# A change to a kernel

A Trainium2 kernel in Tile. Each change is traced through the code before it is run; then its result is given, and at the end why.

## The inputs

From the reference program:

~~~python
D_MODEL = 1024
BATCH = 1
SEQ = 256
DEPTH = 1
CHUNK = 64
D_MIX = 2 * D_MODEL
SSD_WIDTH = D_MIX // 2
SSD_HEAD_DIM = 64
SSD_HEADS = SSD_WIDTH // SSD_HEAD_DIM
SSD_GROUPS = 2
SSD_HPG = SSD_HEADS // SSD_GROUPS
SSD_STATE = 128
SSD_CONV = 4
SSD_CONV_CH = SSD_WIDTH + 2 * SSD_GROUPS * SSD_STATE
SC_WIDTH = D_MIX - SSD_WIDTH
SC_GROUP_DIM = 64
SC_GROUPS = SC_WIDTH // SC_GROUP_DIM
SC_CONV = 3
IN_COLS = SSD_WIDTH + SSD_CONV_CH + SSD_HEADS + 3 * SC_WIDTH
N_EXPERT_GROUPS = 4
EXPERTS_PER_GROUP = 8
N_EXPERTS = N_EXPERT_GROUPS * EXPERTS_PER_GROUP
TOP_K_IN_GROUP = 2
D_FF_EXPERT = D_MODEL // 2
EXPERT_BLOCK = 128
EPS = 1e-6
D_MIX_2 = D_MODEL
D_LRU = D_MIX_2 // 2
LRU_BLOCKS = 8
LRU_BLOCK = D_LRU // LRU_BLOCKS
CONV_WIDTH = 4
LRU_C = 8.0
GLA_HEADS = 4
GLA_DV = (D_MIX_2 - D_LRU) // GLA_HEADS
GLA_DK = GLA_DV // 2
GLA_K = GLA_HEADS * GLA_DK
GLA_V = GLA_HEADS * GLA_DV
GATE_RANK = 16
GATE_TAU = 16.0
D_FF = ((8 * D_MODEL // 3 + 255) // 256) * 256
def setup_inputs(seed=0):
    out = dict(first_inputs(seed))
    for name, value in second_inputs(seed + 1).items():
        if name != "x":
            out[name + "_2"] = value
    return out
def setup_inputs(seed=0):
    import zlib
    import numpy as np
    out = dict(_drawn_inputs(seed))
    spreads = {}
    factors = {'norm1_2': 2.931,
     'lru_ba_2': 42.729,
     'lru_bi_2': 33.63,
     'gla_b_alpha_2': 8.0,
     'gla_norm_2': 6.733,
     'norm2_2': 4.272,
     'final_norm_2': 7.755,
     'conv_b_2': 4.27}
    for name, (base, spread) in spreads.items():
        noise = np.random.default_rng([zlib.crc32(name.encode()), seed]).standard_normal(out[name].shape)
        drawn = base * np.exp(spread * noise) if base else spread * noise
        out[name] = __import__('jax').numpy.asarray(drawn.astype(out[name].dtype))
    for name, factor in factors.items():
        out[name] = (out[name] * factor).astype(out[name].dtype)
    return out
~~~

## The kernel

This version passes the check below. Parts that the changes do not touch are left out, as marked.

~~~python
from collections import deque
from contextlib import ExitStack
import concourse.bass as bass
import concourse.tile as tile
from concourse import mybir
from concourse._compat import with_exitstack
F32 = mybir.dt.float32
F32R = mybir.dt.float32r
I32 = mybir.dt.int32
BF16 = mybir.dt.bfloat16
AF = mybir.ActivationFunctionType
ALU = mybir.AluOpType
AX = mybir.AxisListType
PSUM = bass.MemoryType.PSUM
D = 1024
T = 256
NE = 32
CAP = 32
EPS = 1e-6
RING = 5
FAR = 1000
NF = 22
# ... lines 23 to 26 left out
class Rows:
# ... lines 28 to 30 left out
    def add(self, ap, count):
        self.items.append((self.n, count, ap))
# ... lines 33 to 35 left out
def kernel_body(ctx: ExitStack, tc: tile.TileContext, *aps, dbg=None, stage=9):
# ... lines 37 to 39 left out
    V, S, P, G = nc.vector, nc.scalar, nc.tensor, nc.gpsimd
# ... lines 41 to 43 left out
    const = ctx.enter_context(tc.tile_pool(name="const", bufs=1, reuse_waits="tile"))
    ring = ctx.enter_context(tc.tile_pool(name="ring", bufs=RING))
    split = ctx.enter_context(tc.tile_pool(name="split", bufs=1, reuse_waits="tile"))
    big = ctx.enter_context(tc.tile_pool(name="big", bufs=1, reuse_waits="tile"))
    ctx.enter_context(tc.manual_schedule())
    small = ctx.enter_context(tc.tile_pool(name="small", bufs=2))
    pa = ctx.enter_context(ExitStack())
    work = pa.enter_context(tc.tile_pool(name="pa", bufs=1, reuse_waits="tile"))
    x_in = A["x"].rearrange("o (a p) d -> p (o a) d", p=128)
    h = big.tile([128, 2, D], F32, name="h")
# ... lines 54 to 56 left out
    G.iota(iot, pattern=[[1, 128]], base=0, channel_multiplier=-1)
    ident = const.tile([128, 128], F32, name="ident")
    V.tensor_scalar(ident, iot, 0.0, None, op0=ALU.is_equal)
    identb = const.tile([128, 128], BF16, name="identb")
    V.tensor_scalar(identb, iot, 0.0, None, op0=ALU.is_equal)
    after = const.tile([128, 128], BF16, name="after")
    V.tensor_scalar(after, iot, 0.0, -1.0e30, op0=ALU.is_lt, op1=ALU.mult)
    strict = const.tile([128, 128], F32, name="strict")
    V.tensor_scalar(strict, iot, 0.0, None, op0=ALU.is_gt)
# ... lines 66 to 68 left out
    def gain_rows(nm, eng=None):
        t = big.tile([128, D], F32, name="gain", tag="gain", bufs=2)
        ap = A[nm]
        (eng or nc.sync).dma_start(t, bass.AP(tensor=ap.tensor, offset=ap.offset, ap=[[0, 128], [1, D]]))
# ... lines 73 to 107 left out
            return ring.tile(shape, F32, name="raw", tag="raw")
# ... lines 109 to 115 left out
    def raw_rows(ap, k0, n=4):
        t = raw_tile([128, 4, D])
# ... lines 118 to 137 left out
    G.iota(wfirst, pattern=[[-1, NE]], base=NE, channel_multiplier=0, allow_small_or_imprecise_dtypes=True)
    slots = const.tile([128, 128], F32, name="slots")
    G.iota(slots, pattern=[[1, 128]], base=-FAR, channel_multiplier=0, allow_small_or_imprecise_dtypes=True)
# ... lines 141 to 157 left out
    def rsqrt_of(v, y, tmp, steps=3):
        V.tensor_scalar(tmp.bitcast(I32), v.bitcast(I32), 1, None, op0=ALU.logical_shift_right)
        V.tensor_scalar(y.bitcast(I32), tmp.bitcast(I32), -1.0, MAGIC, op0=ALU.mult, op1=ALU.add)
        for _ in range(steps):
# ... lines 162 to 164 left out
    def token_rstd(src, scratch):
        ss = small.tile([128, 2], F32, name="ss")
        S.activation(scratch[:, 0, :], src[:, 0, :], AF.Square, accum_out=ss[:, 0:1])
        V.scalar_tensor_tensor(scratch[:, 1, :], src[:, 1, :], 1.0, src[:, 1, :], op0=ALU.mult, op1=ALU.mult,
                               accum_out=ss[:, 1:2])
        v = small.tile([128, 2], F32, name="v")
        V.tensor_scalar(v, ss, 1.0 / D, EPS, op0=ALU.mult, op1=ALU.add)
        y = small.tile([128, 2], F32, name="y")
        tmp = small.tile([128, 2], F32, name="tmp")
        rsqrt_of(v, y, tmp)
        return y
    def norm_rows(dst, src, gain):
        y = token_rstd(src, dst)
        for a in range(2):
            V.scalar_tensor_tensor(dst[:, a, :], src[:, a, :], y[:, a:a + 1], gain, op0=ALU.mult, op1=ALU.mult)
    HALF = [(a, n, slice(n * 512, (n + 1) * 512)) for a in range(2) for n in range(2)]
    def rstd_chain(v, y, t):
        V.tensor_scalar(t.bitcast(I32), v.bitcast(I32), 1, None, op0=ALU.logical_shift_right)
        V.tensor_scalar(y.bitcast(I32), t.bitcast(I32), -1.0, MAGIC, op0=ALU.mult, op1=ALU.add)
        V.tensor_scalar(v, v, -0.5, None, op0=ALU.mult)
        for _ in range(3):
            for a in range(2):
# ... lines 187 to 194 stand in the diff
                P.transpose(pt[:, kk, :], src[a][:, k * 128:(k + 1) * 128], ident)
            ks, ts = slice(4 * n, 4 * n + 4), slice(a * 128, (a + 1) * 128)
            S.activation(hi[:, ks, ts], pt, AF.Copy)
            V.tensor_tensor(lo[:, ks, ts], pt, hi[:, ks, ts].bitcast(F32), op=ALU.subtract)
    def across(y, dg):
        for a in range(2):
            V.tensor_scalar(dg[:, a, :], ident, y[:, a:a + 1], None, op0=ALU.mult)
# ... lines 202 to 207 stand in the diff
        lo = split.tile([128, 1024], F32R, name="lo", tag="lo", bufs=bufs)
        n = shape[0] * shape[1]
        hv = hi[:, :n].rearrange("p (a b) -> p a b", a=shape[0])
        lv = lo[:, :n].rearrange("p (a b) -> p a b", a=shape[0])
        S.activation(hv, src, AF.Copy)
        lo_on[0].tensor_tensor(lv, src, hv.bitcast(F32), op=ALU.subtract)
        return hv, lv
    def mm3(o, wh, wl, xh, xl, first, last):
        P.matmul(o, wh, xh, start=first, stop=False)
        P.matmul(o, wh, xl, start=False, stop=False)
        P.matmul(o, wl, xh, start=False, stop=last)
    due = {}
    cur = [0]
    def at(i, f, *args):
        due.setdefault(i, []).append((f, args))
    def later(n, f, *args):
        at(cur[0] + n, f, *args)
    pre = {}
    def at_pre(i, f, *args):
        pre.setdefault(i, []).append((f, args))
    def later_pre(n, f, *args):
        at_pre(cur[0] + n, f, *args)
    def run_units(units, ahead=2, ready=(), pool=lambda i: False):
        n = len(units)
        ready = list(ready)
        while len(ready) < min(ahead, n):
            ready.append(units[len(ready)][0]())
        prev = None
        for i in range(n):
            cur[0] = i
            lo_on[0] = G if pool(i + ahead) else V
            if len(ready) <= i + ahead < n:
                ready.append(units[i + ahead][0]())
            for f, args in pre.pop(i, []):
                f(*args)
            res = units[i][1](ready[i])
            ready[i] = None
            if prev:
                prev()
            for f, args in due.pop(i, []):
                f(*args)
            prev = (lambda f=units[i][2], r=res: f(r)) if units[i][2] else None
        lo_on[0] = V
        cur[0] = n
        if prev:
            prev()
        while due or pre:
            cur[0] = min([*due, *pre])
            for f, args in pre.pop(cur[0], []) + due.pop(cur[0], []):
                f(*args)
# ... lines 258 to 260 left out
    def softplus_parts(x, dst, u):
        S.activation(u, x, AF.Abs)
        S.activation(u, u, AF.Exp, scale=-1.0)
        for f in log1p_steps(u, dst):
            f()
    def conv_taps(dst, o, w, n):
        S.activation(dst, o, AF.Copy, scale=w(n - 1))
# ... lines 268 to 275 left out
    eloads.append((NE - 1, "d"))
    def load_expert():
        if eloads:
            e, m = eloads.popleft()
            t = EW[e, m] = raw_tile([128, 4, D] if m == "d" else [128, 8, 512])
            src = {"g": wg, "u": wu, "d": wd}[m][e].rearrange("(k p) c -> p k c", p=128)
            n = (4 if m == "d" else 8) // (4 if e == NE - 1 else 1)
            for k in range(0, t.shape[1], n):
                nc.sync.dma_start(t[:, k:k + n, :], src[:, k:k + n, :])
            if not eloads:
                more_raw(None, 0)
        elif skip:
            skip.pop()
# ... lines 289 to 292 left out
    R2 = {}
    loads2 = deque([("kq", 1024), ("lx", 0), ("v", 1536), ("lg", 512), ("g", 2048), (("wo", 0), 0), (("wo", 1), 0)])
    for c in range(11):
        loads2.append((("fi", c), 0))
        if c % 2 == 1:
            loads2.append((("fo", c // 2), 0))
    loads2.append((("fo", 5), 0))
    def load_next2():
        if loads2:
            nm, c0 = loads2.popleft()
            if nm[0] == "wo":
                R2[nm] = raw_rows(wo2, 4 * nm[1])
            elif nm[0] == "fo":
                R2[nm] = raw_rows(wfo, 4 * nm[1], min(4, NF - 4 * nm[1]))
            elif nm[0] == "fi":
                t = R2[nm] = raw_tile([128, 8, 2, 256])
                for i in range(2):
                    c0 = i * 128 * NF + nm[1] * 256
                    nc.sync.dma_start(t[:, :, i, :], wfi[:, c0:c0 + 256].rearrange("(k p) c -> p k c", p=128))
            elif nm == "kq":
                t = R2[nm] = raw_tile([128, 8, 512])
                for c in (256, 0):
                    nc.sync.dma_start(t[:, :, c:c + 256], wcols("w_in_2", c0 + c, 256))
            else:
                R2[nm] = raw_cols("w_in_2", c0)
# ... lines 318 to 321 left out
    hnh = work.tile([128, 8, T], F32R, name="hnh", tag="hnh")
    hnl = work.tile([128, 8, T], F32R, name="hnl", tag="hnl")
# ... lines 324 to 336 left out
    for _ in range(RING):
        load_next()
    with ExitStack() as pp:
        psp = pp.enter_context(tc.tile_pool(name="psA0", bufs=1, space=PSUM, reuse_waits="tile"))
        xn = work.tile([128, 2, D], F32, name="xn", tag="xdt")
        norm_rows(xn, h, gmix)
        to_channels([xn[:, a, :] for a in range(2)], lambda a, n: psp.tile([128, 4, 128], F32, name="tp", tag="tp", bufs=4), hnh, hnl)
    ps = psum_a.enter_context(tc.tile_pool(name="psA", bufs=1, space=PSUM, reuse_waits="tile"))
    sums = ps.tile([64, T], F32, name="sums")
    def col_unit(src, c0, after, m=128, tag="mm"):
# ... lines 347 to 353 stand in the diff
        return sp, mm, after
    dtx = work.tile([16, T], F32, name="dtx")
    ac = work.tile([16, T], F32, name="ac")
    ach = work.tile([64, T], F32R, name="ach")
    sel = work.tile([64, 16], F32R, name="sel")
    nega = work.tile([128, 16], F32, name="nega")
    tmaj = work.tile([128, 5, 16], F32, name="tmaj")
    ts32 = [work.tile([128, 2, 16], F32, name=f"ts{i}") for i in range(3)]
    V.memset(ach.bitcast(F32), 0.0)
    V.memset(sel.bitcast(F32), 0.0)
    for r in (0, 32):
        V.tensor_copy(sel[r:r + 16, :], ident[:16, :16])
    def turned(dst_shape, rows):
        n = rows.shape[0]
        pt = ps.tile(dst_shape, F32, name="tp", tag="tp")
# ... lines 369 to 371 left out
    def turned_back(tok, n):
        pt = ps.tile([16, T], F32, name="tp", tag="tp")
# ... lines 374 to 378 left out
    def dt_a():
        S.activation(nega, alog, AF.Exp)
        V.tensor_copy(ts32[0], turned([128, 2, 16], dtx))
        later(1, dt_b)
    def dt_b():
        softplus_parts(ts32[0], ts32[1], ts32[2])
        later(1, dt_c)
    def dt_c():
# ... lines 387 to 389 left out
        later(1, dt_d)
    def dt_d():
        pt = turned_back(ts32[2], 16)
        for b in range(2):
            s = slice(b * 128, (b + 1) * 128)
            V.tensor_tensor_scan(ac[:, s], ones[:16], pt[:, s], 0.0, op0=ALU.mult, op1=ALU.add)
        later(1, dt_e)
    def dt_e():
        S.activation(ach[0:16, :], ac, AF.Copy)
# ... lines 399 to 403 left out
    def turn_rows(rows, cols, r0, n):
        tr = ps.tile([128, 128], F32, name="tp", tag="tp")
        P.transpose(tr[:, :n], rows[r0:r0 + n, :], ident[r0:r0 + n, r0:r0 + n])
        V.tensor_copy(cols[:, r0:r0 + n], tr[:, :n])
    def after_xbc(dst, t):
        def f(o):
            acc = work.tile([128, T], F32, name="cacc", bufs=2)
            conv_taps(acc, o, lambda j: cols1[:, c_cw + 12 * j + t:c_cw + 12 * j + t + 1], 4)
            later(1, lambda: S.activation(dst, acc, AF.Silu, bias=cols1[:, c_cb + t:c_cb + t + 1]))
# ... lines 413 to 416 left out
    def do_cb(g):
        p = ps.tile([128, 384], F32, name="tp", tag="tp")
        P.matmul(p[:, 0:256], bc[:, g, 0:128], bc[:, 2 + g, :], start=True, stop=True)
        P.matmul(p[:, 256:384], bc[:, g, 128:256], bc[:, 2 + g, 128:256], start=True, stop=True)
        S.activation(cb[:, g, :], p, AF.Copy)
    xdt = {}
    def do_xdt(j):
        if j == 0:
            xdt["t"] = work.tile([128, 2, D], F32, name="xdt", tag="xdt")
        p = ps.tile([128, 2, 128], F32, name="tp", tag="tp")
# ... lines 427 to 433 left out
    def do_decay(j):
        e = work.tile([128, 2, 384], F32, name="ed", bufs=3)
        for i in range(2):
# ... lines 437 to 441 left out
            P.matmul(p[:, 0:128], identb, after, start=False, stop=False)
            P.matmul(p[:, 256:384], identb, after, start=False, stop=True)
            for b, r in enumerate((2, 4, 3)):
                s = slice(b * 128, (b + 1) * 128)
# ... lines 446 to 449 left out
    def do_y(j):
        e = E.pop(j)
        p = ps.tile([128, T], F32, name="yp", tag="yp")
        for i in range(2):
            c = slice(j * 128 + i * 64, j * 128 + (i + 1) * 64)
# ... lines 455 to 457 left out
    def do_ysq(j):
        sq = work.tile([128, T], F32, name="sq", bufs=3)
        S.activation(sq, xs[:, j, :], AF.Square)
# ... lines 461 to 465 left out
        later(1, sm)
    def after_z(j):
        def f(o):
# ... lines 469 to 471 left out
            later(1, do_ysq, j)
# ... lines 473 to 476 left out
    def rows_rstd(src, n, c, key):
        v = work.tile([16, T], F32, name="rr" + key)
        sst[key] = v
        S.activation(v[:n], src, AF.Copy, scale=1.0 / c)
        def mid():
            V.tensor_scalar(ts32[0][:, :, :n], turned([128, 2, 16], v[:n])[:, :, :n], EPS, None, op0=ALU.add)
            rsqrt_of(ts32[0][:, :, :n], ts32[1][:, :, :n], ts32[2][:, :, :n])
        def end():
            S.activation(v[:n], turned_back(ts32[1], n)[:n], AF.Copy)
        later(1, mid)
        later(2, end)
    def do_ssd_scale(g):
        p = ps.tile([128, T], F32, name="tp", tag="tp")
# ... lines 490 to 493 left out
    def make_selb():
        sst["selb"] = selb = work.tile([16, D], F32, name="selb", tag="bc")
        G.tensor_copy(selb.rearrange("p (h c) -> p h c", h=16),
# ... lines 497 to 506 left out
    def after_c(j):
        def f(o):
            if j % 4 == 0:
                scc["t"] = work.tile([128, 4, T], F32, name="scc", tag="scc")
            S.activation(scc["t"][:, j % 4, :], o, AF.Copy)
# ... lines 512 to 514 left out
    def after_v(j):
        def f(o):
            u = scc["t"][:, j % 4, :]
            V.tensor_tensor(u, u, o, op=ALU.mult)
            later(1, conv_taps, sc[:, j, :], u,
# ... lines 520 to 523 left out
    def after_b(j):
        def f(o):
            V.tensor_tensor(sc[:, j, :], sc[:, j, :], o, op=ALU.mult)
            later(1, do_scsq, j)
# ... lines 528 to 530 left out
    def do_scsq(j):
        sq = work.tile([128, T], F32, name="sq", bufs=3)
        S.activation(sq, sc[:, j, :], AF.Square)
# ... lines 534 to 537 left out
        later(1, sm)
    def src(nm):
        return lambda: R[nm]
    gains = []
    units = [col_unit(src("bc"), t * 128, after_xbc(bc[:, t, :], 8 + t)) for t in range(4)]
    units.append(col_unit(lambda: wdt, 0, after_dt, m=16))
    units += [col_unit(src(f"xs{t // 4}"), (t % 4) * 128, after_xbc(xs[:, t, :], t)) for t in range(8)]
    for hf in range(2):
        for nm, mk in (("c", after_c), ("v", after_v), ("b", after_b)):
            units += [col_unit(src(f"{nm}{hf}"), i * 128, mk(hf * 4 + i)) for i in range(4)]
    units += [col_unit(src(f"z{j // 4}"), (j % 4) * 128, after_z(j)) for j in range(8)]
# ... lines 549 to 552 left out
    at(15, lambda: G.tensor_tensor(wr, wr, cols2[:, c_nffn:c_nffn + 8].unsqueeze(2).to_broadcast([128, 8, 36]),
                                   op=ALU.mult))
    at(16, lambda: gains.append(gain_rows("norm_ffn")))
# ... lines 556 to 569 left out
    po, yhi = {}, {}
    ylo = {}
    def split_rows(m, g):
        if g == 0:
            yhi[m] = work.tile([128, 8, T], F32R, name="yhi", tag=("hnh", "xdt")[m])
            if m == 0:
                lo = work.tile([128, 8, T], F32R, name="ylo", tag="hnl")
                ylo[0, 0], ylo[0, 1] = lo[:, 0:4, :], lo[:, 4:8, :]
        if m == 1:
            ylo[1, g] = work.tile([128, 4, T], F32R, name="ylo", tag=("scc", "bc")[g])
        js = slice(4 * g, 4 * g + 4)
# ... lines 581 to 602 stand in the diff
    korder = list(range(8, 16)) + list(range(8))
    units += [row_unit(k, i) for i, k in enumerate(korder)]
    early = []
    for j in range(2):
        at(len(units) - 2 + j, lambda j=j: early.append(piece_split(0, j)))
    run_units(units)
    pa.close()
    c2 = ctx.enter_context(tc.tile_pool(name="c2", bufs=1, reuse_waits="tile"))
    wa2 = c2.tile([128, 4, 64], F32, name="wa2")
    wi2 = c2.tile([128, 4, 64], F32, name="wi2")
    wal = c2.tile([16, 256], F32, name="wal")
# ... lines 614 to 616 left out
    def block2_consts():
# ... lines 618 to 623 left out
        t1_, t2_ = [small.tile([128, 4], F32, name=f"lam{i}") for i in range(2)]
# ... lines 625 to 628 left out
        gains.append(gain_rows("final_norm", nc.gpsimd))
        V.tensor_tensor(gc, cols2[:, c_fn:c_fn + 8], cols2[:, c_n1:c_n1 + 8], op=ALU.mult)
    moe = ExitStack()
    mo = moe.enter_context(tc.tile_pool(name="mo", bufs=1, reuse_waits="tile"))
    xn = mo.tile([128, 2, D], F32, name="xnf")
    rkm = mo.tile([128, 2, NE], F32, name="rkm")
    gt = mo.tile([128, 2, NE], F32, name="gtd")
    cnti = mo.tile([1, NE], I32, name="cnti")
    cmax = mo.tile([1, 1], I32, name="cmax")
    mx_stack = ExitStack()
    mx = mx_stack.enter_context(tc.tile_pool(name="mx", bufs=1, reuse_waits="tile"))
    mr_stack = ExitStack()
    more_raw(mr_stack.enter_context(tc.tile_pool(name="mr", bufs=1, reuse_waits="tile")), 2)
    for _ in range(2):
        load_expert()
    XS = {}
    hT = mx.tile([128, 8, T], F32, name="hT", tag="xse", bufs=2)
# ... lines 646 to 655 stand in the diff
            for kk in range(4):
                P.transpose(pt[:, kk, :], h[:, a, n * 512 + kk * 128:n * 512 + (kk + 1) * 128], ident)
            d = hT[:, 4 * n:4 * n + 4, a * 128:(a + 1) * 128]
            if a:
                V.tensor_copy(d, pt)
            else:
                S.activation(d, pt, AF.Copy)
        G.tensor_tensor(xn[:, a, :], h[:, a, :], gffn, op=ALU.mult)
    for a in range(2):
        for k in range(8):
            P.matmul(L[:, a, :], hT[:, k, a * 128:(a + 1) * 128], wr[:, k, :], start=(k == 0), stop=(k == 7))
# ... lines 667 to 673 left out
    sq = big.tile([128, D], F32, name="gain", tag="gain", bufs=2)
    for a in range(2):
        S.activation(sq, h[:, a, :], AF.Square, accum_out=ss[:, a:a + 1])
    def rstd_steps():
        v = small.tile([128, 2], F32, name="v")
        y = small.tile([128, 2], F32, name="y")
        t = small.tile([128, 2], F32, name="t")
        c = [slice(a, a + 1) for a in range(2)]
        steps = [lambda: V.tensor_scalar(v, ss, 1.0 / D, EPS, op0=ALU.mult, op1=ALU.add),
# ... lines 683 to 685 left out
        for _ in range(3):
# ... lines 687 to 707 left out
    gl = L[:, :, 0:4]
# ... lines 709 to 714 left out
    chain = first_max(gl, 4, mg, og)
# ... lines 716 to 724 left out
    for i, f in enumerate(chain):
        f()
        if i >= 6 and steps:
            steps.pop(0)()
            if not steps:
                for n in range(2):
                    for a in range(2):
                        x = xn[:, a, n * 512:(n + 1) * 512]
                        S.activation(x, x, AF.Copy, scale=rs[:, a:a + 1])
    ex, d, gw = t1(4, "ex"), t1(1, "d"), t1(1, "gw")
    def gates():
# ... lines 736 to 738 left out
        for a in range(2):
            S.activation(ex[:, a, :], ex[:, a, :], AF.Exp, scale=rs[:, a:a + 1], accum_out=gw[:, a, :])
            S.activation(d[:, a, :], d[:, a, :], AF.Exp, scale=rs[:, a:a + 1])
        g1, g2 = t1(1, "g1"), t1(1, "g2")
        V.tensor_scalar(g1, d, 1.0, None, op0=ALU.add)
        V.tensor_tensor(g1, g1, gw, op=ALU.mult)
        V.reciprocal(g1, g1)
        V.tensor_tensor(g2, g1, d, op=ALU.mult)
# ... lines 747 to 751 left out
    with ExitStack() as pp:
# ... lines 753 to 765 left out
        def slots_turn(g):
# ... lines 767 to 770 left out
            S.activation(c, p, AF.Copy)
# ... lines 772 to 778 left out
        V.tensor_tensor(ex, gl, bcl(mg, 4), op=ALU.subtract)
        V.tensor_tensor(d, m2, m1, op=ALU.subtract)
        HS = {}
        def gather(g, hf):
            if g == 0:
                p = ps.tile([128, 4, 128], F32, name="gp", tag="mm", bufs=3)
            else:
                p = ps.tile([128, 4, 128], F32, name="gp", tag="gp")
            for kk in range(4):
                k = 4 * hf + kk
                for a in range(2):
                    P.matmul(p[:, kk, :], xn[:, a, k * 128:(k + 1) * 128], OT[g][:, a, :], start=(a == 0),
                             stop=(a == 1))
            ks = slice(4 * hf, 4 * hf + 4)
# ... lines 793 to 795 left out
            src = p.rearrange("p k (e c) -> p k e c", e=4)
            S.activation(xv[:, :, :, 0:32], src, AF.Copy)
            V.tensor_tensor(xv[:, :, :, 32:64], src, xv[:, :, :, 0:32].bitcast(F32), op=ALU.subtract)
        P1, PY = {}, {}
        def piece(e, j):
            x0 = 64 * (e % 4)
            def mm(w):
# ... lines 803 to 811 left out
            return (lambda: piece_split(e, j)), mm, None
        def evac(e, i):
            t = mx.tile([64, 512], F32, name=f"p1s{i}")
            S.activation(t, P1[e, i], AF.Copy)
            P1[e, i] = t
        def turn(e):
            p = ps.tile([128, 4, 64], F32, name="p2", tag="p2")
            for i in range(2):
                t = P1.pop((e, i))
# ... lines 821 to 826 left out
        def down(e, f):
            if e % 4 == 0 and f == 0:
                PY[e // 4] = [ps.tile([128, 512], F32, name=f"py{n}") for n in range(2)]
            r = slice(32 * (e % 4), 32 * (e % 4) + 32)
# ... lines 831 to 836 left out
        def y_out(g):
            yh = split.tile([128, D], F32R, name="hi", tag="hi", bufs=4)
            yl = split.tile([128, D], F32R, name="lo", tag="lo", bufs=4)
            gs = CT[g][1]
            for n in range(2):
                ns = slice(n * 512, (n + 1) * 512)
                S.activation(yh[:, ns], PY[g][n], AF.Copy, scale=gs)
                V.scalar_tensor_tensor(yl[:, ns], PY[g][n], gs, yh[:, ns].bitcast(F32), op0=ALU.mult, op1=ALU.subtract)
            ysb[g] = yh, yl
        def combine(g, a, n, tag=("pc", 2)):
            p = ps.tile([128, 512], F32, name="pc", tag=tag[0], bufs=tag[1])
            ns = slice(n * 512, (n + 1) * 512)
            for i in range(2):
                P.matmul(p, CT[g][0][:, a, :], ysb[g][i][:, ns], start=(i == 0), stop=(i == 1))
            V.tensor_tensor(h[:, a, ns], h[:, a, ns], p, op=ALU.add)
        def overflow():
            mr_stack.close()
            over = nc.values_load(cmax[0:1, 0:1], min_val=0, max_val=T)
            with tc.If(over > CAP), ExitStack() as ov:
                op_ = ov.enter_context(tc.tile_pool(name="ov", bufs=1))
                ow = ov.enter_context(tc.tile_pool(name="ow", bufs=2))
                def block(e, base):
# ... lines 859 to 902 left out
                    for n in range(2):
                        ns = slice(n * 512, (n + 1) * 512)
# ... lines 905 to 910 left out
                    for a in range(2):
                        for n in range(2):
                            ns = slice(n * 512, (n + 1) * 512)
# ... lines 914 to 922 left out
        X2, early2 = {}, []
        def pools2():
            hn = ctx.enter_context(tc.tile_pool(name="hn", bufs=1, side="right", reuse_waits="tile"))
            X2["pool"] = ExitStack()
            xc = X2["pool"].enter_context(tc.tile_pool(name="xc", bufs=1, side="right", reuse_waits="tile"))
            X2["hi"], X2["lo"] = [hn.tile([128, 8, T], F32R, name=f"hn{i}") for i in "hl"]
            X2["g"] = xc.tile([128, 2, D], F32, name="g2")
            X2["x"] = xc.tile([128, 512], F32, name="junk2")
            X2["sh"], X2["sg"] = [small.tile([128, 2, 2], F32, name=f"s{i}") for i in "hg"]
# ... lines 932 to 941 left out
        def last_turned(g):
            c = CT[g][0].rearrange("p a t -> p (a t)")
            hi, lo = X2["hi"], X2["lo"]
# ... lines 945 to 972 left out
        ps = pp.enter_context(tc.tile_pool(name="psE", bufs=1, space=PSUM, reuse_waits="tile"))
# ... lines 974 to 1007 left out
        run_units([piece(e, j) for e in range(NE) for j in range(8)], ready=early)
# ... lines 1009 to 1014 left out
    with ExitStack() as pc:
        hnh, hnl = X2["hi"], X2["lo"]
        gains += [gain_rows("norm2_2", nc.gpsimd), gain_rows("final_norm_2", nc.gpsimd)]
        mix = ExitStack()
        mw = mix.enter_context(tc.tile_pool(name="mw", bufs=1, reuse_waits="tile"))
        rsb = mw.tile([128, T], F32, name="rsb")
        v4, y4, t4 = [small.tile([128, 4], F32, name=f"w{i}") for i in range(3)]
        v1, v2, y1, y2, t2 = v4[:, 0:2], v4[:, 2:4], y4[:, 0:2], y4[:, 2:4], t4[:, 0:2]
        dg = mw.tile([128, 2, 128], F32, name="dg", tag="sq2", bufs=2)
# ... lines 1024 to 1036 left out
        ps = psm.enter_context(tc.tile_pool(name="psC", bufs=1, space=PSUM, reuse_waits="tile"))
        def buf(name, tag=None, dt=F32):
            return mw.tile([128, 4, T], dt, name=name, tag=tag or name)
        SCALE = 4
# ... lines 1041 to 1056 left out
        def more_bufs():
            nonlocal al, s2, vt
            X2["pool"].close()
            mw2 = mix.enter_context(tc.tile_pool(name="mw2", bufs=1, side="right", reuse_waits="tile"))
            al, s2, vt = [mw2.tile([128, 4, T], F32, name=n, tag=n) for n in ("al", "s2", "vt")]
            vt = vt.rearrange("p (a c) t -> p a (c t)", a=2)
# ... lines 1063 to 1083 left out
            p = ps.tile([128, 2, T], F32, name="tp", tag="tq")
# ... lines 1085 to 1098 left out
        def lru_u():
            S.activation(s2, s2, AF.Sqrt)
            G.tensor_tensor(s2, s2, ix, op=ALU.mult)
# ... lines 1102 to 1104 left out
        def after_lg(t):
            def f(o):
                nonlocal gl
                if t == 0:
                    gl = X2["mw2"].tile([128, 4, T], F32, name="gl", tag="gl")
                V.tensor_tensor(gl[:, t, :], o, rsb, op=ALU.mult)
# ... lines 1111 to 1113 left out
        def lru_gelu():
            S.activation(gl, gl, AF.Gelu_apprx_tanh)
        def lru_out(t):
            if t == 0:
                act["lh"], act["ll"] = [X2["mw2"].tile([128, 4, T], F32R, name="l" + n, tag=n) for n in ("al", "s2")]
            V.tensor_tensor(gl[:, t, :], gl[:, t, :], rg[:, t, :], op=ALU.mult)
            S.activation(act["lh"][:, t, :], gl[:, t, :], AF.Copy)
        def lru_lo(t):
            V.tensor_tensor(act["ll"][:, t, :], gl[:, t, :], act["lh"][:, t, :].bitcast(F32), op=ALU.subtract)
# ... lines 1123 to 1126 left out
        Z = {}
        def after_z(o):
            V.tensor_tensor(zs, o[:16], rsb[:16], op=ALU.mult)
            later_pre(1, zf)
        def zf():
            Z["p"] = p = ps.tile([128, 2, T], F32, name="tp", tag="tp")
            for j in range(2):
                P.matmul(p[:, j, :], wal[:, j * 128:(j + 1) * 128], zs, start=True, stop=True)
            later(0, zexp)
        def zexp():
# ... lines 1137 to 1139 left out
            S.activation(zu, zu, AF.Exp, scale=-1.0)
            poly = log1p_steps(zu, za)
            def steps(n):
                for _ in range(n):
                    poly.pop(0)()
                if poly:
                    later(1, steps, 2)
                else:
                    later(1, la)
            later(1, steps, 4)
        def la():
# ... lines 1151 to 1156 left out
            later(2, lambda: [S.activation(za, za, AF.Exp, scale=1.0 / 16),
                              S.activation(eb.unsqueeze(3), be, AF.Exp, scale=1.0 / 16)])
            later(2, kq_decay)
# ... lines 1160 to 1163 left out
        def after_k(j):
            return lambda o: V.tensor_tensor(kd[:, j, :], o, rsb, op=ALU.mult)
        def after_q(j):
            def f(o):
                V.scalar_tensor_tensor(qs[:, j, :], o, 0.125, rsb, op0=ALU.mult, op1=ALU.mult)
# ... lines 1169 to 1171 left out
        def k_turn():
            p = ps.tile([128, 2, 256], F32, name="tp", tag="tp")
# ... lines 1174 to 1177 left out
            later(0, V.tensor_copy, Z["kdt"], p)
        def v_unit(i):
            def sp():
                return hilo(R2["v"][:, 2 * i:2 * i + 2, :], (2, 512))
            def mm(w):
                if i == 0:
                    Z["v"] = [ps.tile([128, 512], F32, name="op", tag="op", bufs=2) for _ in range(2)]
                for a in range(2):
                    ts = slice(a * 128, (a + 1) * 128)
                    for kk in range(2):
                        k = 2 * i + kk
                        P.matmul(Z["v"][a], hnh[:, k, ts], w[0][:, kk, :], start=(k == 0), stop=False)
                        P.matmul(Z["v"][a], hnh[:, k, ts], w[1][:, kk, :], start=False, stop=False)
                        P.matmul(Z["v"][a], hnl[:, k, ts], w[0][:, kk, :], start=False, stop=(k == 7))
            def af(_):
                for a in range(2):
                    S.activation(vt[:, a, :], Z["v"][a], AF.Copy, scale=y2[:, a:a + 1])
                load_next2()
            return sp, mm, af if i == 3 else None
        st = [None] + [mw.tile([128, 2, 128], F32, name=f"st{c}") for c in range(1, 4)]
        sT = {}
        def update(c):
            r = slice((c % 2) * 64, (c % 2) * 64 + 64)
            p = ps.tile([128, 2, 128], F32, name="tp", tag="tp")
            for hd in range(4):
                o0 = (hd % 2) * 64
                P.matmul(p[o0:o0 + 64, hd // 2, :], Z["kdt"][r, c // 2, hd * 64:(hd + 1) * 64],
                         vt[r, c // 2, hd * 128:(hd + 1) * 128], start=True, stop=True)
# ... lines 1206 to 1212 left out
            later(0, fin)
        def scores(a):
            sT[a] = mw.tile([128, 4, 128], F32, name="sT", tag=("zu", "za")[a])
            ts = slice(a * 128, (a + 1) * 128)
            for s in range(2):
                p = ps.tile([128, 2, 128], F32, name="sc", tag=("tq", "ss")[s])
                r = slice(s * 64, s * 64 + 64)
                for j in range(2):
                    P.matmul(p[:, j, :], kd[r, j, ts], qs[r, j, ts], start=True, stop=True)
                later(0, lambda p=p, s=s: V.tensor_tensor(sT[a][:, s::2, :], p,
                                                          diag[:, None, :].to_broadcast([128, 2, 128]), op=ALU.mult))
        def after_g(hd):
            def f(o):
                if hd % 2 == 0:
                    Z["sg", hd // 2] = mw.tile([128, 2, T], F32, name="sg", tag=("wab0", "wab1")[hd // 2])
                V.tensor_tensor(Z["sg", hd // 2][:, hd % 2, :], o, rsb, op=ALU.mult)
# ... lines 1229 to 1234 left out
        def og_gate():
            for i in range(2):
                o = Z["og", i]
                G.tensor_tensor(o, o, Z["sg", i], op=ALU.mult)
        def attend(hd):
            if hd % 2 == 0:
                Z["og", hd // 2] = mw.tile([128, 2, T], F32, name="og", tag=("zb", "kd")[hd // 2])
            r = slice((hd % 2) * 64, (hd % 2) * 64 + 64)
            j = hd // 2
            p = ps.tile([128, T], F32, name="op", tag="op", bufs=2)
            for a in range(2):
                P.matmul(p[:, a * 128:(a + 1) * 128], vt[:, a, hd * 128:(hd + 1) * 128], sT[a][:, hd, :],
# ... lines 1247 to 1251 left out
            def evac():
                S.activation(sq, p, AF.Square)
                V.tensor_scalar(Z["og", hd // 2][:, hd % 2, :], p, cols2[:, c_gn:c_gn + 1], None, op0=ALU.mult)
            def sums_():
                if hd == 0:
                    Z["ss"] = ps.tile([4, T], F32, name="ss", tag="ss")
                P.matmul(Z["ss"], col4[:, 3 - hd:7 - hd], sq, start=(hd == 0), stop=(hd == 3))
            later(0, evac)
            later_pre(1, sums_)
        n3 = [mw.tile([128, 2, 4], F32, name=f"n{i}") for i in range(3)]
        def gla_norm0():
            Z["nv"] = mw.tile([4, T], F32, name="nv", tag="zs")
            S.activation(Z["nv"], Z["ss"], AF.Copy, scale=1.0 / 128)
        def gla_norm1():
            p = ps.tile([128, 2, 4], F32, name="tp", tag="tp")
            for b in range(2):
                P.transpose(p[:, b, :], Z["nv"][:, b * 128:(b + 1) * 128], ident[:4, :4])
            def fin():
                V.tensor_scalar(n3[0], p, EPS, None, op0=ALU.add)
                rsqrt_of(*n3)
            later(0, fin)
        def gla_norm2():
            p = ps.tile([4, T], F32, name="tp", tag="tp")
            for b in range(2):
                P.transpose(p[:, b * 128:(b + 1) * 128], n3[1][:, b, :], ident)
            later(0, lambda: S.activation(Z["nv"], p, AF.Copy))
        def gla_scale(i):
            Z["bn", i] = p = ps.tile([128, 2, T], F32, name="bn", tag=("tp", "tq")[i])
            for n in range(2):
                hd = 2 * i + n
                P.matmul(p[:, n, :], ident[:4, hd:hd + 1].to_broadcast([4, 128]), Z["nv"], start=True, stop=True)
        def gla_split(i):
            o = Z["og", i]
            V.tensor_tensor(o, o, Z["bn", i], op=ALU.mult)
            if i == 0:
                act["gh"] = buf("gh", "xf", F32R)
            hi = act["gh"][:, 2 * i:2 * i + 2, :]
            lo = mw.tile([128, 2, T], F32R, name="gl_", tag=("zu", "za")[i])
            S.activation(hi, o, AF.Copy)
# ... lines 1291 to 1315 stand in the diff
        def src2(nm):
            return lambda: R2[nm]
        def from_scale(f):
            return lambda o: at(SCALE, f, o)
        units = [col_unit(lambda: wz2, 0, from_scale(after_z), m=16, tag="ss")]
        units += [col_unit(src2("kq"), 256 + j * 128, from_scale(after_k(j))) for j in range(2)]
        units += [col_unit(src2("kq"), j * 128, after_q(j), tag=("mm", "op")[j]) for j in range(2)]
        units += [col_unit(src2("lx"), t * 128, after_lx(t)) for t in range(4)]
        units += [v_unit(i) for i in range(4)]
        units += [col_unit(src2("lg"), t * 128, after_lg(t)) for t in range(4)]
        units += [col_unit(src2("g"), t * 128, after_g(t)) for t in range(4)]
        units += [row_unit2(i) for i in range(8)]
        at_pre(13, k_turn)
        at_pre(13, scores, 0)
        at_pre(14, scores, 1)
        for c in range(3):
            at_pre(14 + c, update, c)
        for hd in range(4):
# ... lines 1334 to 1340 stand in the diff
            at_pre(23 + i, gla_scale, i)
            at(23 + i, gla_split, i)
        for t in range(4):
            at(14 + t // 2, lru_exp, t)
        at(16, lru_q)
        at(17, lru_u)
        for t in range(4):
            at(18 + t // 2, lru_scan, t)
            at(19 + t // 2, lru_out, t)
            at(20 + t // 2, lru_lo, t)
        at(18, lru_gelu)
        at(1, scales2)
        at_pre(SCALE, lambda: across_mm(dg, rsb, ps.tile([128, T], F32, name="rsp", tag="tq")))
        at(SCALE, rows2_)
        at(5, more_bufs)
        at(3, masks)
        early3 = []
# ... lines 1358 to 1369 stand in the diff
        late = pc.enter_context(tc.tile_pool(name="late", bufs=1, reuse_waits="tile"))
        xn = late.tile([128, 2, D], F32, name="xn3")
        rsb = late.tile([128, T], F32, name="rsb3")
        dg = late.tile([128, 2, 128], F32, name="dg3")
        junk = late.tile([128, 512], F32, name="junk")
        def squares():
            for a, n, ns in HALF:
                S.activation(junk, h[:, a, ns], AF.Square, accum_out=X2["sh"][:, a, n:n + 1])
        def mean_rstd():
            V.tensor_tensor(v1, X2["sh"][:, :, 0], X2["sh"][:, :, 1], op=ALU.add)
            V.tensor_scalar(v1, v1, 1.0 / D, EPS, op0=ALU.mult, op1=ALU.add)
            rstd_chain(v1, y1, t2)
        squares()
        with ExitStack() as pp:
            ps = pp.enter_context(tc.tile_pool(name="psF", bufs=1, space=PSUM, reuse_waits="tile"))
            sgf, actf = {}, {}
            def gate_unit(f):
                def after(o):
                    t = sgf[f] = late.tile([128, T], F32, name="sgf", bufs=3)
                    V.tensor_tensor(t, o, rsb, op=ALU.mult)
# ... lines 1390 to 1418 stand in the diff
            units = []
            for f in range(NF):
                units += [gate_unit(f), up_unit(f)]
# ... lines 1422 to 1442 stand in the diff
        'lru_wi_2', 'lru_bi_2', 'lru_lambda_2', 'gla_w_alpha_2', 'gla_b_alpha_2', 'gla_norm_2', 'w_out_2',
        'norm2_2', 'w_ffn_in_2', 'w_ffn_out_2', 'final_norm_2']
_OUTS = [((1, 256, 1024), 'float32')]
def kernel(**inputs):
    import numpy as _np
    import concourse.bacc as _bacc
    import concourse.tile as _tile
    from concourse import mybir as _mybir
    from concourse.bass_utils import run_bass_kernel_spmd as _run
    nc = _bacc.Bacc("TRN2", target_bir_lowering=False, num_devices=1)
    arrays, args = {}, []
    for name in _INS:
        a = _np.ascontiguousarray(inputs[name])
        arrays[f"in_{name}_dram"] = a
        args.append(nc.dram_tensor(f"in_{name}_dram", a.shape, _mybir.dt.from_np(a.dtype), kind="ExternalInput").ap())
    for i, (shape, dtype) in enumerate(_OUTS):
        dt = _mybir.dt.from_np(_np.dtype(dtype))
        args.append(nc.dram_tensor(f"out_{i}_dram", shape, dt, kind="ExternalOutput").ap())
# ... lines 1461 to 1464 left out
~~~

## The check

Each version is built for the chip and then run in the instruction-level simulator with its race detector on. The run must end, and the outputs must be finite and agree with the reference within bounds. A version can fail by a data race, a semaphore race, a deadlock, NaN or inf, wrong values, a read of memory that it has not written, or a refusal by the build. The simulator fills memory that was never written with NaN and refuses most reads of bytes that still belong to an earlier tile. Tile gives a tile its slot at its first write; tiles of one tag take their slots in the order in which the code first writes them, while other ready work may be reordered; a deadlock over slots is found when the kernel is built.

## Change 1, to the kernel above

~~~diff
--- before.py
+++ after.py
@@ -187,8 +187,8 @@
                 c = slice(a, a + 1)
                 V.scalar_tensor_tensor(t[:, c], y[:, c], y[:, c], v[:, c], op0=ALU.mult, op1=ALU.mult)
             V.scalar_tensor_tensor(y, t, 1.5, y, op0=ALU.add, op1=ALU.mult)
-    def to_channels(src, tiles, hi, lo):
-        for a, n, _ in HALF:
+    def to_channels(src, tiles, hi, lo, quarters=((0, 0), (0, 1), (1, 0), (1, 1))):
+        for a, n in quarters:
             pt = tiles(a, n)
             for kk in range(4):
                 k = 4 * n + kk
@@ -202,6 +202,22 @@
     def across_mm(dg, dst, p):
         P.matmul(p, ones, dg.rearrange("p a b -> p (a b)"), start=True, stop=True)
         S.activation(dst, p, AF.Copy)
+    def row_products(po, i, n, act, w, held, hold, order, done=None):
+        held.append((act, w))
+        if n - hold <= i < n - 1:
+            return
+        for a, j in order:
+            ts, ns = slice(a * 128, (a + 1) * 128), slice(j * 512, (j + 1) * 512)
+            for m, ((yh, yl), (wh, wl)) in enumerate(held):
+                end = i == n - 1 and m == len(held) - 1
+                P.matmul(po[a, j], yh[:, ts], wh[:, 0, ns], start=(i == 0), stop=False)
+                P.matmul(po[a, j], yh[:, ts], wl[:, 0, ns], start=False, stop=False)
+                P.matmul(po[a, j], yl[:, ts], wh[:, 0, ns], start=False, stop=end)
+            if i == n - 1 and done:
+                done(a, j)
+        held.clear()
+    A_MAJOR = [(0, 0), (0, 1), (1, 0), (1, 1)]
+    N_MAJOR = [(0, 0), (1, 0), (0, 1), (1, 1)]
     lo_on = [V]
     def hilo(src, shape, bufs=4):
         hi = split.tile([128, 1024], F32R, name="hi", tag="hi", bufs=bufs)
@@ -347,7 +363,7 @@
         def sp():
             return hilo(src()[:, :, c0:c0 + m], (8, m))
         def mm(w):
-            o = ps.tile([128, T], F32, name="mm", tag=tag, bufs={"mm": 3, "op": 2}.get(tag, 1))
+            o = ps.tile([128, T], F32, name="mm", tag=tag, bufs={"mm": 3, "op": 2, "pp": 2}.get(tag, 1))
             for k in range(8):
                 mm3(o[:m], w[0][:, k, :], w[1][:, k, :], hnh[:, k, :], hnl[:, k, :], k == 0, k == 7)
             return o
@@ -581,22 +597,19 @@
         src = (xs, sc)[m][:, js, :]
         S.activation(yhi[m][:, js, :], src, AF.Copy)
         V.tensor_tensor(ylo[m, g], src, yhi[m][:, js, :].bitcast(F32), op=ALU.subtract)
+    held = []
+    def add_rows(a, n):
+        ns = slice(n * 512, (n + 1) * 512)
+        V.tensor_tensor(h[:, a, ns], h[:, a, ns], po[a, n], op=ALU.add)
     def row_unit(k, i):
         def sp():
             return hilo(R[k // 4][:, k % 4:k % 4 + 1, :], (1, D))
         def mm(w):
-            wh, wl = w
-            yh, yl = yhi[k // 8][:, k % 8, :], ylo[k // 8, k % 8 // 4][:, k % 4, :]
             if i == 0:
                 for a, n, tag, bufs in ((0, 0, "acb", 2), (0, 1, "acb", 2), (1, 0, "yp", 1), (1, 1, "mm", 3)):
                     po[a, n] = ps.tile([128, 512], F32, name="po", tag=tag, bufs=bufs)
-            for a in range(2):
-                ts = slice(a * 128, (a + 1) * 128)
-                for n in range(2):
-                    ns = slice(n * 512, (n + 1) * 512)
-                    P.matmul(po[a, n], yh[:, ts], wh[:, 0, ns], start=(i == 0), stop=False)
-                    P.matmul(po[a, n], yh[:, ts], wl[:, 0, ns], start=False, stop=False)
-                    P.matmul(po[a, n], yl[:, ts], wh[:, 0, ns], start=False, stop=(i == 15))
+            row_products(po, i, 16, (yhi[k // 8][:, k % 8, :], ylo[k // 8, k % 8 // 4][:, k % 4, :]), w, held, 2, A_MAJOR,
+                         add_rows)
             if i % 4 == 3:
                 load_next()
         return sp, mm, None
@@ -646,10 +659,6 @@
     gffn = gains[0]
     ss = small.tile([128, 2], F32, name="ss")
     L = ps.tile([128, 2, 36], F32, name="L", tag="acb", bufs=2)
-    for a in range(2):
-        for n in range(2):
-            ns = slice(n * 512, (n + 1) * 512)
-            V.tensor_tensor(h[:, a, ns], h[:, a, ns], po[a, n], op=ALU.add)
     for a in range(2):
         for n in range(2):
             pt = ps.tile([128, 4, 128], F32, name="tp", tag=("mm", "tp", "mm", "yp")[2 * a + n], bufs=(3, 1, 3, 1)[2 * a + n])
@@ -1291,25 +1300,29 @@
             V.tensor_tensor(lo, o, hi.bitcast(F32), op=ALU.subtract)
             act[i] = hi, lo
         po = {}
-        def rows_mm(k, n_k, a_hi, a_lo, w, tags=None):
-            wh, wl = w
+        def rows_mm(k, n_k, act_, w, tags, hold, order, done):
             if k == 0:
                 for i, (a, n, _) in enumerate(HALF):
                     po[a, n] = ps.tile([128, 512], F32, name="po", tag=tags[i], bufs=3 if tags[i] == "mm" else 2)
-            for a in range(2):
-                ts = slice(a * 128, (a + 1) * 128)
-                for n in range(2):
-                    ns = slice(n * 512, (n + 1) * 512)
-                    P.matmul(po[a, n], a_hi[:, ts], wh[:, 0, ns], start=(k == 0), stop=False)
-                    P.matmul(po[a, n], a_hi[:, ts], wl[:, 0, ns], start=False, stop=False)
-                    P.matmul(po[a, n], a_lo[:, ts], wh[:, 0, ns], start=False, stop=(k == n_k - 1))
+            row_products(po, k, n_k, act_, w, held, hold, order, done)
+        TURN3 = {(0, 1): [(0, 0)], (1, 1): [(1, 0), (0, 1), (1, 1)]}
+        def mixed(a, n):
+            ns = slice(n * 512, (n + 1) * 512)
+            if not x3:
+                x3.extend(X2["mw2"].tile([128, D], F32, name="x3", tag=t) for t in ("gl", "vt"))
+            V.tensor_tensor(h[:, a, ns], h[:, a, ns], po[a, n], op=ALU.add)
+            (V if a else G).tensor_tensor(x3[a][:, ns], h[:, a, ns], gains[2][:, ns], op=ALU.mult)
+            for b in TURN3.get((a, n), ()):
+                to_channels(x3, lambda a, n: ps.tile([128, 4, 128], F32, name="tp", tag=("tp", "tq", "ss", "mm")[2 * a + n],
+                                                     bufs=(1, 1, 1, 3)[2 * a + n]), hnh, hnl, [b])
+        x3 = []
         def row_unit2(k):
             def mm(w):
                 if k < 4:
                     hi, lo = [act[n][:, k, :] for n in ("lh", "ll")]
                 else:
                     hi, lo = [t[:, k % 2, :] for t in act[k // 2 - 2]]
-                rows_mm(k, 8, hi, lo, w, ("op", "op", "mm", "mm"))
+                rows_mm(k, 8, (hi, lo), w, ("op", "op", "mm", "mm"), 2, N_MAJOR, mixed)
                 if k % 4 == 3:
                     load_next2()
             return (lambda: hilo(R2["wo", k // 4][:, k % 4:k % 4 + 1, :], (1, D))), mm, None
@@ -1334,7 +1347,7 @@
             at_pre(17 + hd // 2, attend, hd)
         at(19, gla_norm0)
         at_pre(20, gla_norm1)
-        at_pre(21, gla_norm2)
+        at_pre(22, gla_norm2)
         at(21, g_silu)
         at(22, og_gate)
         for i in range(2):
@@ -1358,12 +1371,6 @@
         for j in range(2):
             at(len(units) - 2 + j, lambda j=j: early3.append(hilo(R2["fi", 0][:, :, j, 0:128], (8, 128))))
         run_units(units, ready=early2, pool=lambda i: i in (4, 6, 7, 8, 9, 10, 11, 12))
-        x3 = [X2["mw2"].tile([128, D], F32, name="x3", tag=n) for n in ("gl", "vt")]
-        for a, n, ns in HALF:
-            V.tensor_tensor(h[:, a, ns], h[:, a, ns], po[a, n], op=ALU.add)
-            (V if a else G).tensor_tensor(x3[a][:, ns], h[:, a, ns], gains[2][:, ns], op=ALU.mult)
-        to_channels(x3, lambda a, n: ps.tile([128, 4, 128], F32, name="tp", tag=("tp", "tq", "ss", "mm")[2 * a + n],
-                                             bufs=(1, 1, 1, 3)[2 * a + n]), hnh, hnl)
         psm.close()
         mix.close()
         dump("x3", h)
@@ -1390,29 +1397,45 @@
                     def silu():
                         S.activation(t, t, AF.Silu)
                         G.tensor_tensor(t, t, rsb, op=ALU.mult)
-                    later(1, silu)
-                return col_unit(lambda: R2["fi", f // 2][:, :, 0, :], (f % 2) * 128,
-                                after if f else lambda o: later(1, after, o))
+                    later(1 if f else 0, silu)
+                return col_unit(lambda: R2["fi", f // 2][:, :, 0, :], (f % 2) * 128, after if f > 1 else lambda o: at(SCALE, after, o),
+                                tag="pp" if f == 2 else "mm")
             def up_unit(f):
                 def after(o):
-                    later(1, gated, o)
+                    at(max(cur[0] + 1, SCALE + 1 + f), gated, o)
                     if f % 2 == 1:
                         load_next2()
                 def gated(o):
                     t = sgf.pop(f)
                     V.tensor_tensor(t, t, o, op=ALU.mult)
                     later(1, act_split, f, t)
-                return col_unit(lambda: R2["fi", f // 2][:, :, 1, :], (f % 2) * 128,
-                                after if f else lambda o: later(1, after, o))
+                return col_unit(lambda: R2["fi", f // 2][:, :, 1, :], (f % 2) * 128, after, tag="pp" if f == 1 else "mm")
             def act_split(f, t):
                 hi = late.tile([128, T], F32R, name="ah", bufs=5)
                 lo = late.tile([128, T], F32R, name="al", bufs=5)
                 S.activation(hi, t, AF.Copy)
                 V.tensor_tensor(lo, t, hi.bitcast(F32), op=ALU.subtract)
                 actf[f] = hi, lo
+            o_ap = out.rearrange("o (a p) d -> p (o a) d", p=128)
+            fs = [[small.tile([128, 1], F32, name=f"f{a}{i}") for i in range(4)] for a in range(2)]
+            def final(a, n):
+                ns = slice(n * 512, (n + 1) * 512)
+                x, (s0, s1, v, y) = xn[:, a, :], fs[a]
+                V.tensor_tensor(h[:, a, ns], h[:, a, ns], po[a, n], op=ALU.add)
+                S.activation(junk, h[:, a, ns], AF.Square, accum_out=(s0, s1)[n])
+                (V if a and n else G).tensor_tensor(x[:, ns], h[:, a, ns], gains[3][:, ns], op=ALU.mult)
+                if n:
+                    V.tensor_tensor(v, s0, s1, op=ALU.add)
+                    V.tensor_scalar(v, v, 1.0 / D, EPS, op0=ALU.mult, op1=ALU.add)
+                    S.activation(v, v, AF.Sqrt)
+                    V.reciprocal(y, v)
+                    S.activation(x[:, 0:512], x[:, 0:512], AF.Copy, scale=y)
+                    nc.scalar.dma_start(o_ap[:, a, 0:512], x[:, 0:512])
+                    V.tensor_scalar(x[:, 512:], x[:, 512:], y, None, op0=ALU.mult)
+                    nc.sync.dma_start(o_ap[:, a, 512:], x[:, 512:])
             def out_unit(f):
                 def mm(w):
-                    rows_mm(f, NF, *actf.pop(f), w, ("po", "po", "pp", "pp"))
+                    rows_mm(f, NF, actf.pop(f), w, ("po", "po", "pp", "pp"), 3, A_MAJOR, final)
                     if f % 4 == 3:
                         load_next2()
                 return (lambda: hilo(R2["fo", f // 4][:, f % 4:f % 4 + 1, :], (1, D))), mm, None
@@ -1422,21 +1445,9 @@
                 if f >= 3:
                     units.append(out_unit(f - 3))
             units += [out_unit(NF - 3), out_unit(NF - 2), out_unit(NF - 1)]
-            at(0, lambda: [mean_rstd(), across(y1, dg)])
-            at_pre(2, lambda: across_mm(dg, rsb, ps.tile([128, T], F32, name="rsp", tag="rsp")))
-            run_units(units, ready=early3)
-            for a, n, ns in HALF:
-                V.tensor_tensor(h[:, a, ns], h[:, a, ns], po[a, n], op=ALU.add)
-                G.tensor_tensor(xn[:, a, ns], h[:, a, ns], gains[3][:, ns], op=ALU.mult)
-            squares()
-            mean_rstd()
-        o_ap = out.rearrange("o (a p) d -> p (o a) d", p=128)
-        for a, n, ns in HALF:
-            if n == 0:
-                S.activation(xn[:, a, ns], xn[:, a, ns], AF.Copy, scale=y1[:, a:a + 1])
-            else:
-                V.tensor_scalar(xn[:, a, ns], xn[:, a, ns], y1[:, a:a + 1], None, op0=ALU.mult)
-            (nc.scalar if n == 0 else nc.sync).dma_start(o_ap[:, a, ns], xn[:, a, ns])
+            at(1, lambda: [mean_rstd(), across(y1, dg)])
+            at_pre(SCALE, lambda: across_mm(dg, rsb, ps.tile([128, T], F32, name="rsp", tag="rsp")))
+            run_units(units, ready=early3, pool=lambda i: i in (3, 4))
 _INS = ['x', 'norm_mix', 'w_in', 'ssd_conv_w', 'ssd_conv_b', 'dt_bias', 'a_log', 'd_skip', 'ssd_norm',
         'sc_conv_w', 'sc_norm', 'w_out', 'norm_ffn', 'w_router_group', 'w_router_expert', 'w_gate', 'w_up',
         'w_down', 'final_norm', 'norm1_2', 'w_in_2', 'conv_w_2', 'conv_b_2', 'lru_wa_2', 'lru_ba_2',
~~~

### Trace

1. Hunks in order.
 - `to_channels` takes a `quarters` list.
 - `row_products` with `held`/`hold` replaces the row matmul loops; it calls `done(a, j)` per PSUM bank.
 - `col_unit` learns tag "pp" with 2 buffers.
 - First output projection: hold 2, `add_rows` moves the `h` additions into the last unit.
 - Second projection: hold 2, `N_MAJOR`, `mixed` moves the x3 work and the transposes into the last unit.
 - `gla_norm2` moves from pre 21 to pre 22.
 - FFN: gate and up callbacks are rescheduled around `SCALE`, with "pp" for gate 2 and up 1, and hold 3.
 - Tail: `final` does norm and store per half; `mean_rstd` moves to 1 and `across_mm` to pre 4.

2. `row_products`, n=16, hold=2. i=0: `held` has one entry, 14 <= 0 is false, so 3 matmuls go to each bank with start on the first. i=7: the same with no start. i=14: 14 <= 14 < 15, return with one entry held. i=15: two entries per bank, `end` true only at m=1, so each bank gets 16 contributions and one stop. Then `held.clear()`. For n=8 the held trip is 6; for n=22 they are 19 and 20. Every contribution arrives once.

3. Do held weights outlive their "hi"/"lo" slots (4)? At the end of the first projection the splits are N-4, N-3, N-2, N-1, then `early` 0 at due N-2 and `early` 1 at due N-1. Early 0 takes the slot of N-4 and early 1 that of N-3, both already multiplied; N-2 and N-1 keep theirs. At the FFN end the held weights are out 19, 20, 21: three slots of four, with no early split. The "ah"/"al" tiles have 5 buffers and at most f=18..21 live there. The suspicion ends here.

4. `mixed`: the last row unit is index 28 of 29. (0,0) and (1,0) write the left halves of x3[0] and x3[1]; (0,1) finishes x3[0], then transposes block (0,0), which reads `src[0][:, 0:512]`, already written. (1,1) does the other three blocks. `hnh` was last needed by column units, index at most 20. PSUM tags "tp", "tq", "ss" are single; "mm" has po in two of three slots and the third takes block (1,1). `x3 = []` exists before the first call. The VectorE/GpSimd inputs are SBUF except the single PSUM `po` on VectorE, which is legal.

5. `gla_norm2` at pre 22: `n3` is produced in due 20 through `later(0, fin)`, scheduled from a pre call. Its own `later(0, ...)` lands in due 22, popped later in the same trip. `gla_scale(0)` reads `Z["nv"]` at pre 23. Order holds.

6. FFN unit indices: g0=0, u0=1, g1=2, u1=3, g2=4, u2=5, g3=6, u3=7, o0=8. Banks: mm 3 + pp 2 + po 2 + rsp 1 = 8. `mean_rstd` at due 1 precedes `across_mm` at pre 4; `rsb` is written at pre 4, before the first `after` reads it.

7. Callbacks by hand. At i=1, `prev()` runs g0's `at(SCALE, after, o)`, so due[4] = [after0]. At i=2, u0 registers `at(max(3, 5), gated, o)`, so due[5] holds gated0. At i=3, g1 adds after1 to due[4]. At i=4, `prev()` for u1 registers gated1 at 6. Then `for f, args in due.pop(i, [])` pops due[4] and iterates it.

8. Where does `later(1 if f else 0, silu)` put silu of f=0? after0 runs inside the loop over the already popped list with `cur[0]` = 4. `later(0, ...)` calls `at(4, ...)`, and `due.setdefault(i, [])` makes a fresh due[4]. The loop iterates the old list. Trip i=5 pops only key 5. The fresh due[4] is met only in the closing `while due or pre`, after all units. Step 5's `later(0)` was safe because it came from a pre call; this one comes from a due call, so it is not.

9. Consequence for data: gated0 at due 5 does `t = sgf.pop(0)` and multiplies a value that has had neither Silu nor the second `rsb` factor; act_split(0) at due 6 uses it. Feature block 0 (128 of the FFN channels) would be wrong. After the last unit, `S.activation(t, t, AF.Silu)` and a GpSimd multiply still touch t0.

10. Consequence for slots: `sgf` has `bufs=3`. t0 and t1 are first written at due 4, t2 at i=5 by `prev()`. t3 is first written at i=7 by `prev()`, on VectorE. Which tile could have given up a slot? t0 has its last accessors at the program's end, and a tile's release depends on all accessors. t1: gated1 at due 6, then act_split(1) at due 7, which follows `prev()` of i=7 in the code and contains a VectorE subtract reading t1. t2: gated2 at due 7, also later. So t3's VectorE write wants a slot held by instructions behind it. Without the misplaced silu, t0 would be free after act_split(0) at due 6 and t3 would fit.

11. Under `tc.manual_schedule()`, taken as keeping the code order, t3's multiply waits for a release behind it on the same engine: a slot cycle, found at build. It does not depend on whether slots are taken round-robin or from a free pool. If the scheduler could move act_split(1) and the late silu forward, the build would go on and step 9 would give wrong numbers.

12. `final`: `junk`, `xn` halves, `fs` tiles with distinct names; each half is written before the scale and store that read it. po is complete at `done`. `A_MAJOR` gives n=0 before n=1, so s0 is ready. `dg` and `y1` finish early. Nothing further arises.

13. Weighing: silu of f=0 is certain to be postponed past every unit. It is met first as three held `sgf` slots at t3's first write, a deadlock over slots; wrong values come second should the build get through. The forecast is a deadlock.

Verdict before the run: it deadlocks (chance of passing: 4 in 100).

### Result

The version deadlocked.

~~~text
DeadlockException: Deadlock detected!
Tile sgf_7884 (needed by I-7885, InstTensorTensor from kernel.py::1396) is waiting for a slot of tag 'sgf' (without tag= or offset=, a tile's tag is its name) of pool 'late' (bufs=3); all of that tag's slots are held by sgf_7781, sgf_7783, sgf_7814.
Tile raw_8084 (needed by I-8085, InstDMACopy from kernel.py::327) is waiting for a slot of tag 'raw' (without tag= or offset=, a tile's tag is its name) of pool 'ring' (bufs=5); all of that tag's slots are held by raw_7407, raw_7478, raw_7583, raw_7779, raw_7911.
Tile mm_7924 (needed by I-7925, InstMatmult from kernel.py::232) is waiting for a slot of tag 'mm' (without tag= or offset=, a tile's tag is its name) of pool 'psF' (bufs=3); all of that tag's slots are held by mm_7789, mm_7823, mm_7859.
If the tiles on a line above must be live at the same time, raise bufs= for their tag or give some of them another tag.
  line 1472, in kernel: with _tile.TileContext(nc) as tc:
~~~

## Trying a fix

Steps 8 and 10 found it. sgf_7884 is t3; its holders sgf_7781, sgf_7783 and sgf_7814 are t0, t1 and t2. mm_7789, u2's output, also awaits gated2 behind t3's write, so mm_7924 waits too. Silu 0 must run between after0 and gated0.

~~~diff
--- before.py
+++ after.py
@@ -1398,5 +1398,8 @@
                         S.activation(t, t, AF.Silu)
                         G.tensor_tensor(t, t, rsb, op=ALU.mult)
-                    later(1 if f else 0, silu)
+                    if f:
+                        later(1, silu)
+                    else:
+                        silu()
                 return col_unit(lambda: R2["fi", f // 2][:, :, 0, :], (f % 2) * 128, after if f > 1 else lambda o: at(SCALE, after, o),
                                 tag="pp" if f == 2 else "mm")
~~~

Silu 0 now runs in trip 4, before gated0 in due 5, so t0 is finished by act_split(0) in due 6 and t3 finds a slot in trip 7. Postponing it by one trip would put it behind gated0 in the same list. The recounted mm and pp slots suffice. The remaining risk is a fault in the new tail or in the second projection that the build had not reached; both traced clean. Chance of passing: 85 in 100.

The patched version passed the check.

The run confirms the cause and the fix: the build completes and the outputs agree, though the patched version was not run on a chip. The patch cures the fault, with the silu of f=0 in the trip that the change named for it and no part of the change given up. The printed `later(0, ...)` calls in `zf`, `k_turn`, `update`, `scores`, `attend` and the `gla_norm` functions start from pre calls, so none of them needs mending. The other hunks passed together and were not tested singly.

## Why change 1 failed

The deciding rule comes from `run_units`: `for f, args in due.pop(i, [])` removes a trip's list before running it, so a callback in that list cannot queue anything that the same trip of the main loop will still run. Before change 1, `later(1, silu)` always named a future key, and for f=0 the gate's `after`, the silu and `gated` fell on successive trips. The direct call in the patch also puts the Silu before its use, so it removes the wrong order of the data together with the slot cycle.

On a chip. The build stops while the instructions are being ordered, so no program exists and nothing reaches a chip.

The trace in hindsight. Step 8 decided it: the fresh `due[4]` is reached only in the closing loop. Step 10 turned it into three held `sgf` slots at the write for f=3.

Recounted against the code: `gated` for f=0, 1, 2 at 5, 6, 7, `act_split` for f=0 and 1 at 6 and 7, eight PSUM banks, row unit index 28 of 29. These hold.

Step 4 was wrong to call `po` the single PSUM input: `to_channels`, which `mixed` calls, also has VectorE read `pt` from PSUM. Each of these instructions takes only one tensor from PSUM, so the conclusion that they are legal stands.

Step 11 leaned on an assumption about `tc.manual_schedule()`; the result settles that the build found no way round. Step 9's wrong values were never met, since the failing version was not run; the patched version lacks that fault. Its pass agrees, in the simulator, with the closings of steps 3, 4, 5 and 12.

To carry over. When a change moves callbacks onto fixed trips of a queue that pops a list before running it, check whether any callback re-queues on the current trip, and trace when that entry runs and which tile slots stay held until then.
